# Transformer stack with mixed, stick-breaking and differential attention and feed-forward blocks

A Trainium2 kernel in raw Bass, and a series of changes to it. Each change is traced through the code, then its result is given.

The kernel keeps the activations transposed in `x`, eight blocks of 512 columns, and runs a sequence of norms, projections, attention variants and feed-forward blocks over them. Weights come in by `fetch` on the SP queue and `split` cuts those for `rows` and `cols` into a high and a low part, so that `rows` and `cols` form each of their products from three matmuls into PSUM banks. Each engine has its own instruction list; `mark` attaches a semaphore increment to an instruction and `wait` puts a `wait_ge` in front of a later one. Buffers come from rings (`WB`, `FB`, `RB`, `STB` in SBUF; `MB`, `XB`, `XT`, `OB` over eight banks): `take` asserts that a slot is free, and `empty_after` returns it with the marks that its next writer has to await. `interleave` and `stream` decide the order in which projection steps and attention steps are appended to the lists.

## The inputs

The reference program's inputs, by name, type and shape:

~~~text
x: float32 [1, 512, 1024]
positions: int32 [1, 512]
norm_mix_g: float32 [1, 1024]
w_in: float32 [1, 1024, 7072]
rel_bias: float32 [1, 8, 257]
hgrn_lb_logits: float32 [1, 512]
hgrn_norm_g: float32 [1, 64]
mla_q_norm_g: float32 [1, 256]
mla_kv_norm_g: float32 [1, 128]
mla_w_uq: float32 [1, 256, 768]
mla_w_ukv: float32 [1, 128, 1024]
w_branch: float32 [1, 3, 512, 1024]
w_out: float32 [1, 1024, 1024]
norm_ffn_g: float32 [1, 1024]
w_ff1: float32 [1, 1024, 4096]
w_ff2: float32 [1, 4096, 1024]
final_norm_g: float32 [1024]
positions_2: int32 [1, 512]
attn_norm_2: float32 [2, 1024]
w_in_2: float32 [2, 1024, 3072]
w_out_2: float32 [2, 1024, 1024]
q_norm_2: float32 [1, 64]
k_norm_2: float32 [1, 64]
lambda_q1_2: float32 [1, 64]
lambda_k1_2: float32 [1, 64]
lambda_q2_2: float32 [1, 64]
lambda_k2_2: float32 [1, 64]
sub_norm_2: float32 [1, 128]
ffn_norm_2: float32 [2, 1024]
w_gate_2: float32 [2, 1024, 2816]
w_up_2: float32 [2, 1024, 2816]
w_down_2: float32 [2, 2816, 1024]
~~~

## The kernel

This version passes the check below. Parts that the changes do not touch are left out, as marked.

~~~python
from contextlib import ExitStack
import numpy as np
import concourse.bass as bass
from concourse import mybir
ALU = mybir.AluOpType
ACT = mybir.ActivationFunctionType
F32 = mybir.dt.float32
F32R = mybir.dt.float32r
U32 = mybir.dt.uint32
I32 = mybir.dt.int32
AX = mybir.AxisListType.X
P = 128
T = 512
D = 1024
NEG = -1e30
EPS = 1e-6
LAM_INIT = 0.8 - 0.6 * float(np.exp(-0.3))
CN = ["ident", "onesD", "negU", "negones", "bd64", "ones128",
      "A1", "A2", "A3", "A4", "A5", "A6", "AQ", "AK", "M1", "M2", "M3", "M4", "M5", "M6"]
CX = {"eps": 0, "one": 1, "invA": 2, "invB": 18}
CX.update({n: 26 + i * P for i, n in enumerate(CN)})
NFIRST = 26 + 2 * P
NCONST = 26 + len(CN) * P
def const_array():
    c = np.zeros((P, NCONST), np.float32)
    i = np.arange(P)
    a, b = i[:, None], i[None, :]
    same = a // 64 == b // 64
    def put(n, v):
        c[:, CX[n]:CX[n] + P] = v
    put("ident", a == b)
    put("onesD", 1.0 / D)
    put("negU", -1.0 * (a >= b))
# ... lines 34 to 50 left out
GW = [("mix", 8), ("ffn", 8), ("fin", 8), ("attn0", 8), ("attn1", 8), ("ffn0", 8), ("ffn1", 8),
      ("mq", 2), ("mkv", 1), ("hg", 1), ("sub", 1), ("far", 8), ("qn", 16), ("kn", 16), ("qc", 1), ("kc", 1), ("lam", 256)]
GX = {}
# ... lines 54 to 57 left out
NG = _o
def gains_layout(a):
    def col(v):
        return np.asarray(v, np.float32).reshape(-1, P).T
    def row(v):
        v = np.asarray(v, np.float32).reshape(1, -1)
        return np.broadcast_to(v, (P, v.shape[1]))
    def rest(v):
        v = np.concatenate([np.ones(16, v.dtype), v[16:]])
        return np.concatenate([v, v]).reshape(P, 1)
# ... lines 68 to 85 left out
    def __init__(self, sem, n):
        self.sem, self.n = sem, n
# ... lines 88 to 93 left out
class Engine:
    def __init__(self, sem):
        self.sem, self.n, self.queue, self.passed, self.last = sem, 0, [], {}, None
    def wait(self, *producers):
        for k in marks(producers):
            if self.passed.get(k.sem.name, 0) < k.n:
                self.passed[k.sem.name] = k.n
                self.queue.append(lambda e, k=k: e.wait_ge(k.sem, k.n))
    def go(self, fn):
        self.queue.append(fn)
    def mark(self, fn):
        self.n += 1
        self.queue.append(lambda e: fn(e).then_inc(self.sem, 1))
        return Mark(self.sem, self.n)
    def here(self):
        return Mark(self.sem, self.n)
    def emit(self, e):
# ... lines 111 to 113 left out
    def __init__(self, ring, i):
        self.ring, self.i, self.ap, self.emptied = ring, i, ring.items[i], ring.emptied[i]
    def empty_after(self, *readers):
        self.ring.emptied[self.i] = marks(readers)
        self.ring.order.append(self.i)
# ... lines 119 to 123 left out
    def take(self):
        assert self.order, f"{self.name}: nothing free"
        return Slot(self, self.order.pop(0))
def interleave(main, side, ratio=1.0):
    owed, m, s = 0.0, True, True
    while m or s:
        if m:
            m = next(main, 0) != 0
        owed += ratio
        while s and (owed >= 1 or not m):
            owed -= 1
            s = next(side, 0) != 0
def build(nc, ctx, dram):
    def sem(n):
        return ctx.enter_context(nc.semaphore(n))
    def sb(n, w, dt=F32):
        return ctx.enter_context(nc.sbuf_tensor(n, [P, w], dt))
# ... lines 141 to 144 left out
    C, G = sb("C", NCONST), sb("G", NG)
# ... lines 146 to 148 left out
    RB = Ring("RB", [sb(f"R{i}", 2048, F32R) for i in range(4)])
    FB = Ring("FB", [sb(f"F{i}", 2048) for i in range(9)])
    WB = Ring("WB", [sb(f"W{i}", T) for i in range(8)])
    STB = Ring("STB", [sb(f"st{i}", 8) for i in range(10)])
    misc, pos = sb("misc", 4 * 16 * 2 + 4 * 8 * 2 + 16), sb("posn", 8, I32)
    banks = [ctx.enter_context(nc.psum_tensor(f"ps{i}", [P, T], F32)) for i in range(8)]
    MB, XB, XT, OB = Ring("MB", banks[0:4]), Ring("XB", banks[4:6]), Ring("XT", banks[6:7]), Ring("OB", banks[7:8])
# ... lines 156 to 158 left out
    x_at = [None] * 8
    def on_dve(fn, after=()):
        dve.wait(after)
        return dve.mark(fn)
    def on_act(fn, after=()):
        act.wait(after)
        return act.mark(fn)
    def on_pool(fn, after=()):
        pool.wait(after, pool.here())
        return pool.mark(fn)
    def mm(out, lhsT, rhs, start, stop, after=(), skip=False, count=None):
        pe.wait(after)
        f = pe.mark if (stop if count is None else count) else pe.go
        return f(lambda e: e.matmul(out, lhsT, rhs, start=start, stop=stop, skip_group_check=skip))
    def tr(out, in_, after=()):
        ident = const("ident")
        pe.wait(after)
        return pe.mark(lambda e: e.transpose(out, in_, ident))
    def load(dst, src, name, after=()):
        s = sem(name)
        sp.wait(after)
        sp.go(lambda e: e.dma_start(dst, src).then_inc(s, 16))
        return Mark(s, 16)
    def const(n, w=P):
        return C[:, CX[n]:CX[n] + w]
    def gain(n, i=0, w=1):
        return G[:, GX[n] + i:GX[n] + i + w]
    def activ(out, in_, func, after=(), **k):
        return on_act(lambda e: e.activation(out, in_, func, **k), after)
    def TT(out, a, b, op, after=(), eng="dve"):
        if eng == "pool":
            return on_pool(lambda e: e.tensor_tensor(out, a, b, op), after)
        engines[eng].wait(after)
        return engines[eng].mark(lambda e: e.tensor_tensor(out, a, b, op))
    def TS(out, a, s1, s2, op0, op1, after=()):
        if op1 is None:
            return on_dve(lambda e: e.tensor_scalar(out, a, s1, None, op0), after)
        return on_dve(lambda e: e.tensor_scalar(out, a, s1, s2, op0, op1), after)
    def STT(out, a, s, b, op0, op1, after=()):
        return on_dve(lambda e: e.scalar_tensor_tensor(out=out, in0=a, scalar=s, in1=b, op0=op0, op1=op1), after)
    def copy(out, in_, after=(), eng="dve"):
        if eng == "act":
            return on_act(lambda e: e.copy(out, in_), after)
        if eng == "pool":
            return on_pool(lambda e: e.tensor_copy(out, in_), after)
        engines[eng].wait(after)
        return engines[eng].mark(lambda e: e.tensor_copy(out, in_))
    def fetch(key):
# ... lines 207 to 214 left out
        def go(e):
            src = dram["w"][off:off + P * n].rearrange("(p n) -> p n", p=P)
            return e.dma_start(r.ap[:, 0:n], src).then_inc(sem_, 16)
        sp.wait(r.emptied)
        sp.go(go)
        return r, Mark(sem_, val), n
    def split(key):
        r, landed, n = fetch(key)
        s = whl.take()
        hi, lo = s.ap
        a = copy(hi[:, 0:n], r.ap[:, 0:n], after=[landed, s.emptied], eng="act")
        b = TT(lo[:, 0:n], r.ap[:, 0:n], hi[:, 0:n].bitcast(F32), ALU.subtract, after=[landed, s.emptied, a])
        r.empty_after(a, b)
        split_of[key] = (s, a, b)
    def unit(key):
        if key not in split_of:
            split(key)
        return split_of.pop(key)
    deferred = []
    def defer(n, fn):
        deferred.append([n, fn])
    def deferred_step():
# ... lines 237 to 240 left out
    def stream(units, then=None):
        for i, (key, steps) in enumerate(units):
            u = unit(key)
            nxt = units[i + 1][0] if i + 1 < len(units) else then
            for n, _ in enumerate(steps(u)):
                deferred_step()
                if n == 0 and nxt is not None and nxt not in split_of:
                    split(nxt)
                yield 1
        while deferred:
            deferred.pop(0)[1]()
    def run(units, then=None):
        for _ in stream(units, then):
            pass
    def rows(key, xh, xl, xw, evict):
        _, _, k0, nk, c0, ncol = key
        def steps(u):
            s, a, b = u
            hi = s.ap[0][:, 0:nk * ncol].rearrange("p (k c) -> p k c", k=nk)
            lo = s.ap[1][:, 0:nk * ncol].rearrange("p (k c) -> p k c", k=nk)
            todo = []
            for j in range(ncol // P):
                bk = MB.take()
                cs = slice(j * P, (j + 1) * P)
                for k in range(nk):
                    mm(bk.ap[:], hi[:, k, cs], xh(k), k == 0, False, after=[a, bk.emptied, xw(k)])
                    mm(bk.ap[:], hi[:, k, cs], xl(k), False, False)
                    last = mm(bk.ap[:], lo[:, k, cs], xh(k), False, k == nk - 1, after=b)
                    if k % 2 == 1 and k < nk - 1:
                        yield 1
                todo.append((j, bk, last))
                if j < ncol // P - 1:
                    yield 1
            s.empty_after(last)
            for j, bk, t in todo:
                evict(j, bk, t)
            yield 1
        return (key, steps)
    def joint(first, second):
        (ka, sa), (kb, sb_) = first, second
        def steps(u):
            v = unit(kb)
            ga, gb = sa(u), sb_(v)
            more = True
            while more:
                more = next(ga, 0) != 0
                more = (next(gb, 0) != 0) or more
                if more:
                    yield 1
        return (ka, steps)
    def h_operand():
        return (lambda k: hh[:, k * T:(k + 1) * T], lambda k: hl[:, k * T:(k + 1) * T],
                lambda k: h_parts[k])
    def cols(name, idx, c0, ncol, evict):
        box = {}
        out = []
        for i in range(4):
            key = (name, idx, 2 * i, 2, c0, ncol)
            def steps(u, i=i):
                s, a, b = u
                hi = s.ap[0][:, 0:2 * ncol].rearrange("p (k c) -> p k c", k=2)
                lo = s.ap[1][:, 0:2 * ncol].rearrange("p (k c) -> p k c", k=2)
                if i == 0:
                    box["b"] = [MB.take() for _ in range(4)]
                bks = box["b"]
                last = None
                end = []
                for kk in range(2):
                    k = 2 * i + kk
                    for tt in range(4):
                        o = bks[tt].ap[:, 0:ncol]
                        ts = slice(k * T + tt * P, k * T + tt * P + P)
                        w = ([a, b] if kk == 0 and tt == 0 else []) + (bks[tt].emptied if k == 0 else []) + [h_parts[k]]
                        mm(o, hh[:, ts], hi[:, kk, :], k == 0, False, after=[w])
                        mm(o, hh[:, ts], lo[:, kk, :], False, False)
                        last = mm(o, hl[:, ts], hi[:, kk, :], False, k == 7, count=kk == 1)
                        if k == 7:
                            end.append(last)
                        if tt % 2 == 1 and tt + 4 * kk < 7:
                            yield 1
                s.empty_after(last)
                if i == 3:
                    for tt in range(4):
                        evict(tt, bks[tt], end[tt])
                yield 1
            out.append((key, steps))
        return out
    def parts(hi, lo, src, after=(), eng="dve"):
        a = copy(hi, src, after=after, eng="act")
        b = TT(lo, src, hi.bitcast(F32), ALU.subtract, after=[a, after], eng=eng)
        return a, b
    def square_sum(m, box):
# ... lines 333 to 337 left out
        s = box["w"]
        box["t"] = TT(s.ap[:], s.ap[:], w.ap[:], ALU.add, after=[box["t"], a], eng="dve" if m == 7 else "pool")
        w.empty_after(box["t"])
        if m == 7:
            box["bk"] = OB.take()
            box["t"] = mm(box["bk"].ap[:], const("onesD"), s.ap[:], True, True, after=[box["t"], box["bk"].emptied])
            s.empty_after(box["t"])
    def rstd(out, src, after=(), scale=1.0):
        a = activ(out, src, ACT.Ln, after=after, bias=const("eps", 1)[0:out.shape[0]], scale=scale)
        return activ(out, out, ACT.Exp, after=[a], scale=-0.5), a
    def norm_h(box, gname, wtoks=()):
        r = WB.take()
        t, t0 = rstd(r.ap[:], box["bk"].ap[:], after=[box["t"], r.emptied])
        box["bk"].empty_after(t0)
        last = None
        for m in range(8):
            sl = slice(m * T, (m + 1) * T)
            w = WB.take()
            a = STT(w.ap[:], x[:, sl], gain(gname, m), r.ap[:], ALU.mult, ALU.mult,
                         after=[t, x_at[m], w.emptied])
            pr = parts(hh[:, sl], hl[:, sl], w.ap[:], after=[a, wtoks],
                       eng="pool" if m % 2 else "dve")
            w.empty_after(pr)
            h_parts[m] = list(pr)
            last = a
        r.empty_after(last)
    def norm_from_x(gname, wtoks=()):
        box = {}
        for m in range(0, 8, 2):
            w, v = WB.take(), WB.take()
            a = activ(w.ap[:], x[:, m * T:(m + 1) * T], ACT.Square, after=[x_at[m], w.emptied])
            b = activ(v.ap[:], x[:, (m + 1) * T:(m + 2) * T], ACT.Square, after=[x_at[m + 1], v.emptied])
            a = TT(w.ap[:], w.ap[:], v.ap[:], ALU.add, after=[a, b])
            v.empty_after(a)
            if m == 0:
                box["bk"] = OB.take()
            box["t"] = mm(box["bk"].ap[:], const("onesD"), w.ap[:], m == 0, m == 6, after=[a, box["bk"].emptied], count=True)
            w.empty_after(box["t"])
        norm_h(box, gname, wtoks)
    def sigm(out, src, after=()):
        a = activ(out, src, ACT.Exp, after=after, scale=-1.0)
        b = activ(out, out, ACT.Ln, after=[a], bias=const("one", 1))
        return activ(out, out, ACT.Exp, after=[b], scale=-1.0), a
    def scores(q, k, nk, ready, bias=None):
        b = XB.take()
        S = b.ap[:, 0:nk]
        t = mm(S, q, k, True, True, after=[ready, b.emptied])
        def exps():
            p = WB.take()
            s = STB.take()
            if bias is not None:
                h, near = bias, min(nk, 256)
                BT = x[:, h * 256:(h + 1) * 256]
# ... lines 391 to 412 left out
    def attn(heads, one, v, vw, nv, evict, ahead=1, lag=0):
        PT = FB.take()
        pt = PT.ap[:].rearrange("p (k t) -> p k t", k=4)
        free = [PT.emptied]
        bank = [None]
        def turn(h, qt, p, t, toks):
            b = XT.take()
            for kt in range(qt + 1):
# ... lines 421 to 426 left out
            toks.append(e)
        def pv(h, toks):
            if nv == 128 or h % 2 == 0:
                bank[0] = OB.take()
            bk = bank[0]
            r0 = 0 if nv == 128 else 64 * (h % 2)
            for kt in range(4):
                last = mm(bk.ap[r0:r0 + nv, kt * P:T], v(h, kt), pt[:, kt, kt * P:T], kt == 0, kt == 3,
                               after=[toks, vw(h), bk.emptied])
            free[0] = [last]
            if nv == 128 or h % 2 == 1:
                return evict(h, bk, last)
        toks = {h: [] for h in heads}
        todo = [(h, qt) for h in heads for qt in range(4)]
        queued, exped, ready, ends, after_ends = [], [], [], [], []
        for n in range(len(todo) + 3 + ahead + lag):
            while after_ends:
                after_ends.pop(0)()
            if n < len(todo) and ahead:
                queued.append((todo[n], one(*todo[n])))
            while ends:
                h = ends.pop(0)
                fin = pv(h, toks[h])
                if fin:
                    after_ends.append(fin)
            if len(ready) > lag or (ready and n > len(todo) + ahead):
                h, qt, p, t = ready.pop(0)
                turn(h, qt, p, t, toks[h])
# ... lines 455 to 462 left out
            if exped:
                hq, weights, res = exped.pop(0)
                ready.append(hq + weights(*res))
            if now:
                exped.append(now)
            yield 1
        assert not (queued or exped or ready or ends)
        while after_ends:
            after_ends.pop(0)()
        PT.empty_after(free[0])
    def lend(slots, to=None):
        to = to or XB
        for l in slots:
            to.order.append(len(to.items))
            to.items.append(l.ap)
            to.emptied.append(l.emptied)
        return slots
    def give_back(slots, to=None):
        to = to or XB
        assert len(to.order) == len(to.items)
        for l in reversed(slots):
            to.order.remove(len(to.items) - 1)
            to.items.pop()
            l.empty_after(to.emptied.pop())
    tP = load(pos[:], dram["pos"], "s_p")
    tG = load(G[:], dram["gains"], "s_g")
    tC = load(C[:, 0:NFIRST], dram["consts"][:, 0:NFIRST], "s_c")
    xl = [load(x[:, 2 * i * T:2 * (i + 1) * T], dram["x"][:, 2 * i * T:2 * (i + 1) * T], f"s_x{i}") for i in range(4)]
    x_at[:] = [xl[i // 2] for i in range(8)]
    tz = STB.take()
    for e in ("dve", "act", "pool"):
        copy(tz.ap[:, {"dve": 0, "act": 1, "pool": 2}[e]:][:, 0:1], G[:, 0:1], after=[tC, tG], eng=e)
    wt = WB.take()
    zt = on_dve(lambda e: e.memset(wt.ap[:], 0.0))
    bk = XB.take()
    z = mm(bk.ap[:, 0:P], const("ident"), const("ident"), True, True, after=[tC, tG, zt])
    bk.empty_after(z)
    wt.empty_after(zt)
    cosA, sinA = misc[:, 0:64], misc[:, 64:128]
    cosB, sinB = misc[:, 128:160], misc[:, 160:192]
    nlam = misc[:, 192:193]
    subg = misc[:, 193:194]
    qcol = misc[:, 194:195]
    rope_tok = []
    def rotary(col, inv, n, cos, sin):
        w = WB.take()
        pf = w.ap[:, 0:4]
        ang, kk, r, rc, ad = (w.ap[:, 8 + i * 64:8 + i * 64 + 4 * n] for i in range(5))
        t = copy(pf, pos[:, col:col + 4], after=[tP, w.emptied])
        for tt in range(4):
            a = TS(ang[:, tt * n:(tt + 1) * n], const(inv, n), pf[:, tt:tt + 1], None, ALU.mult, None, after=[t, w.emptied])
        k1 = TS(kk, ang, float(1 / (2 * np.pi)), None, ALU.mult, None, after=[a])
        k2 = TS(kk, kk, 12582912.0, None, ALU.add, None, after=[k1])
        k3 = TS(kk, kk, -12582912.0, None, ALU.add, None, after=[k2])
        c1 = 6.28125
        c2 = float(np.float32(np.round((2 * np.pi - c1) * 2 ** 20) / 2 ** 20))
        c3 = float(2 * np.pi - c1 - c2)
        r1 = STT(r, kk, -c1, ang, ALU.mult, ALU.add, after=[k3])
        r2 = STT(r, kk, -c2, r, ALU.mult, ALU.add, after=[r1])
        r3 = STT(r, kk, -c3, r, ALU.mult, ALU.add, after=[r2])
        r4 = TS(rc, r, float(np.pi / 2), None, ALU.add, None, after=[r3])
        r5 = TS(ad, rc, float(np.pi), float(-2 * np.pi), ALU.is_gt, ALU.mult, after=[r4])
        r6 = TT(rc, rc, ad, ALU.add, after=[r5])
        lim = 3.1415925
        r7 = TS(rc, rc, lim, -lim, ALU.min, ALU.max, after=[r6])
        r8 = TS(r, r, lim, -lim, ALU.min, ALU.max, after=[r6])
        s1 = activ(cos, rc, ACT.Sin, after=[r7])
        s2 = activ(sin, r, ACT.Sin, after=[r8])
        w.empty_after(s1, s2)
        rope_tok.extend([s1, s2])
    rotary(0, "invA", 16, cosA, sinA)
    rotary(4, "invB", 8, cosB, sinB)
    act.go(lambda e: nc.scalar.add_instruction(
        mybir.InstLoadActFuncSet(name=nc.get_next_instruction_name(), act_func_set_id=6)))
    w = WB.take()
    L = G[:, GX["lam"]:GX["lam"] + 256].rearrange("p (a b d) -> p a b d", a=2, b=2)
    a = TT(w.ap[:, 0:128].rearrange("p (a d) -> p a d", a=2), L[:, :, 0, :], L[:, :, 1, :], ALU.mult, after=[tG, w.emptied])
    b = on_dve(lambda e: e.tensor_reduce(w.ap[:, 128:130], w.ap[:, 0:128].rearrange("p (a d) -> p a d", a=2),
                                        AX, ALU.add), after=[a])
    b = activ(w.ap[:, 130:132], w.ap[:, 128:130], ACT.Exp, after=[b])
    b = TT(nlam, w.ap[:, 131:132], w.ap[:, 130:131], ALU.subtract, after=[b])
    tlam = TS(nlam, nlam, -LAM_INIT, None, ALU.add, None, after=[b])
    tqc = TS(qcol, gain("qc"), 0.125, None, ALU.mult, None, after=[tG])
    tsub = TS(subg, gain("sub"), 1.0 - LAM_INIT, None, ALU.mult, None, after=[tG])
    w.empty_after(tlam)
    h_hi, h_lo, h_when = h_operand()
    W_IN = ("w_in", 0)
    def tile4(s):
        return s.ap[:].rearrange("p (a t) -> p a t", a=4)
    def dm_proj(name, idx, c0, dst, toks, post):
        out = []
        for j in range(4):
            def ev(_, bk, t, j=j):
                r = post(dst.ap[:, j * T:(j + 1) * T], bk.ap[:], t)
                bk.empty_after(r[1])
                toks[j] = r[0]
            out.append(rows((name, idx, 0, 8, c0 + j * P, P), h_hi, h_lo, h_when, ev))
        return out
    def post_scale(s):
# ... lines 562 to 564 left out
        return f
    def halves(dst, scale):
        even, odd = dst
        z = [on_pool(lambda e: e.memset(even.ap[64:128, :], 0.0), even.emptied),
             on_pool(lambda e: e.memset(odd.ap[0:64, :], 0.0), odd.emptied)]
        def ev(j, bk, t):
            js = slice(j * T, (j + 1) * T)
            r1 = on_act(lambda e: e.mul(even.ap[0:64, js], bk.ap[0:64, :], scale), after=[t, even.emptied])
            r2 = TS(odd.ap[64:128, js], bk.ap[64:128, :], scale, None, ALU.mult, None, after=[t, odd.emptied])
            bk.empty_after(r1, r2)
            return [r1, r2, z]
        return ev
    def q_proj(name, idx, c0, dst, toks, scale):
        put = halves(dst, scale)
        out = []
        for j in range(4):
            def ev(_, bk, t, j=j):
                toks[j] = put(j, bk, t)
# ... lines 583 to 586 left out
    A_Q, A_K, A_V = (FB.take(), FB.take()), FB.take(), FB.take()
    aq, ak, av = [None] * 4, [None] * 4, [None] * 4
    uA = q_proj(*W_IN, 0, A_Q, aq, 0.125)
    uA += dm_proj(*W_IN, 512, A_K, ak, with_free(post_scale(1.0), A_K))
    def ev_copy(slot, toks):
        def ev(tt, bk, t):
            toks[tt] = copy(slot.ap[:, tt * T:(tt + 1) * T], bk.ap[:], after=[t, slot.emptied], eng="act" if tt % 2 else "dve")
            bk.empty_after(toks[tt])
        return ev
    uA += cols(*W_IN, 1024, 512, ev_copy(A_V, av))
    split(uA[0][0])
    split(uA[1][0])
    tC2 = load(C[:, NFIRST:NCONST], dram["consts"][:, NFIRST:NCONST], "s_c2")
    norm_from_x("mix")
    late["bias"] = load(x[:, 0:2048], dram["bias"], "s_b", after=[h_parts])
    keyB = ("w_in", 0, 0, 8, 1536, P)
    run(uA, keyB)
    pe.wait(tC2)
    dve.wait(tC2)
    B_q = (FB.take(), FB.take())
    B_g = FB.take()
    bq, bg = [None] * 4, [None] * 4
    lf = [None] * 4
    bk_tm = {}
    def ev_f(tt, bk, t):
        z = bk.ap[:]
        w = WB.take()
        o = B_f.ap[:, tt * T:(tt + 1) * T]
        a = TS(w.ap[:], z, -1.0, 30.0, ALU.mult, ALU.min, after=[t, w.emptied])
# ... lines 616 to 649 left out
        uB.append(rows(("w_in", 0, 0, 8, 3072 + j * P, P), h_hi, h_lo, h_when, ev_g))
    bv = [None] * 4
    def y_evict(hi, lo, toks):
        def ev(h, bk, t):
            p = h // 2
            sl = slice((p % 4) * T, (p % 4 + 1) * T)
            r = parts(hi[p // 4].ap[:, sl], lo[p // 4].ap[:, sl], bk.ap[:], after=[t, hi[p // 4].emptied, lo[p // 4].emptied])
            bk.empty_after(r)
            toks[p] = list(r)
        return ev
    yA = (RB.take(), RB.take())
    yAt = [None] * 4
    aq4, ak4, av4 = [tile4(b) for b in A_Q], tile4(A_K), tile4(A_V)
    def oneA(h, qt):
        nk = (qt + 1) * P
# ... lines 665 to 712 left out
    def hgrn():
# ... lines 714 to 735 left out
        SS = FB.take()
        Z = on_pool(lambda e: e.memset(SS.ap[:], 0.0), after=SS.emptied)
# ... lines 738 to 740 left out
        def expo(A, p):
            b = XT.take()
            for tt in range(4):
                t = mm(b.ap[:, tt * P:(tt + 1) * P], f4[:, tt, p * P:(p + 1) * P], const(A), True, True,
                       after=[lf, b.emptied])
            w = WB.take()
            a = activ(w.ap[:], b.ap[:], ACT.Exp, after=[t, w.emptied])
            b.empty_after(a)
            return w, a
# ... lines 750 to 758 left out
        def score(p, lv, ops):
# ... lines 760 to 762 left out
            for hf in range(2):
# ... lines 764 to 770 left out
                b.empty_after(u)
                done.append(u)
            for w in slots:
                w.empty_after(t)
            box["sc"] = done
        def states(p):
            eQ, tE = expo("AQ", p)
            bU = [XB.take(), XB.take()]
            for c in range(7):
                rr = slice(64 * (c % 2), 64 * (c % 2) + 64)
                tU = mm(bU[c % 2].ap[:, (c // 2) * P:(c // 2 + 1) * P], k4[rr, c // 2, p * P:(p + 1) * P],
                        v4[rr, c // 2, p * P:(p + 1) * P], True, True, after=[kd, bv, bU[0].emptied, bU[1].emptied])
            prev = box["used"]
            for c in range(7):
                now = []
                for hf in range(2):
                    rr = slice(64 * hf, 64 * hf + 64)
                    U = bU[c % 2].ap[rr, (c // 2) * P + 64 * hf:(c // 2) * P + 64 * hf + 64]
# ... lines 789 to 800 left out
        def output(p, st):
            eQ, tS, tq = st
            O = OB.take()
# ... lines 804 to 854 left out
    def ev_c(tt, bk, t):
# ... lines 856 to 863 left out
        r2, _ = rstd(s.ap[:, 3:4], s.ap[:, 1:2], after=[b], scale=1.0 / 128)
        u1 = TS(o[:, 0:256], bk.ap[:, 0:256], s.ap[:, 2:3], None, ALU.mult, None, after=[r1, c.emptied])
        u2 = TS(o[:, 256:384], bk.ap[:, 256:384], s.ap[:, 3:4], None, ALU.mult, None, after=[r2, c.emptied])
        u3 = copy(o[:, 384:416], bk.ap[:, 384:416], after=[t, c.emptied])
        bk.empty_after(b, u1, u2, u3)
        w.empty_after(b)
        s.empty_after(u1, u2)
        ct[tt] = [u1, u2, u3]
    uC = cols("w_in", 0, 3584, 416, ev_c)
    interleave(stream(uGA, uC[0][0]), hgrn(), 50 / 48)
    for s in yA:
        s.empty_after(pe.here())
    uGB = gate_up(1, yB, yBt)
    run(uC, uGB[0][0])
    def rot(dst1, dst2, x1, x2, cos, sin, tmp, w, wout):
        a = TT(tmp[0], x1, cos, ALU.mult, after=[w], eng="pool")
        b = TT(tmp[1], x2, sin, ALU.mult, after=[w], eng="pool")
        c = TT(tmp[2], x2, cos, ALU.mult, after=[w], eng="pool")
        d = TT(tmp[3], x1, sin, ALU.mult, after=[w], eng="pool")
        e = TT(dst1, tmp[0], tmp[1], ALU.subtract, after=[a, b, c, d, wout], eng="pool")
        f = TT(dst2, tmp[2], tmp[3], ALU.add, after=[c, d, wout], eng="pool")
        return [e, f]
    def attC():
# ... lines 887 to 907 left out
        V = FB.take()
# ... lines 909 to 911 left out
        for g in range(2):
# ... lines 913 to 976 left out
            kc.empty_after(t)
            def one(h, qt, g=g, qT=qT, kT=kT, qTt=qTt, kTt=kTt):
                hh_ = h - 4 * g
                nk = (qt + 1) * P
                return soft1(qT.ap[0:96, hh_ * T + qt * P:hh_ * T + (qt + 1) * P], kT.ap[0:96, hh_ * T:hh_ * T + nk],
                               nk, [qTt[hh_], kTt[hh_]])
# ... lines 983 to 999 left out
    xr = [load(xs[i].ap[:], dram["x"][:, i * 2048:(i + 1) * 2048], f"s_xr{i}", after=[xs[i].emptied]) for i in range(2)]
    def out_units(name, idx, xh, xl_, xw, nk, k0, after=None, add=None):
        out = []
        ncol = 1024 // nk
        for c0 in range(0, D, ncol):
            def ev(j, bk, t, c0=c0):
                mt = c0 // P + j
                o = x[:, mt * T:(mt + 1) * T]
                if add is None:
                    r = TT(o, bk.ap[:], o, ALU.add, after=[t, x_at[mt]])
                else:
                    r = TT(o, bk.ap[:], add[mt // 4].ap[:, (mt % 4) * T:(mt % 4 + 1) * T], ALU.add, after=[t, xr[mt // 4], x_at[mt]])
                bk.empty_after(r)
                x_at[mt] = [r]
                if after:
                    after(mt)
# ... lines 1016 to 1037 left out
                def ev(_, bk, t, j=j):
                    w, w2 = WB.take(), WB.take()
                    a = activ(w.ap[:], bk.ap[:], ACT.Relu, after=[t, w.emptied])
                    b = STT(w2.ap[:], bk.ap[:], 0.0, w.ap[:], ALU.max, ALU.mult, after=[a, w2.emptied])
                    bk.empty_after(b)
                    w.empty_after(b)
                    sl = slice(j * T, (j + 1) * T)
                    pr = parts(hi.ap[:, sl], lo.ap[:, sl], w2.ap[:], after=[b, hi.emptied, lo.emptied])
                    w2.empty_after(pr)
                    toks[j] = list(pr)
# ... lines 1048 to 1071 left out
    class FF1:
        n = 8
        def first(self, c):
            return ("w_ff1", 0, 0, 8, c * 512, P)
        def __call__(self, c, f=ffn_first()):
# ... lines 1077 to 1084 left out
    ffn(8, ff, "w_ff2", 0, after_stat(box), ("w_in_2", 0, 0, 8, 0, P))
    r = WB.take()
    t, t0 = rstd(r.ap[:], box["bk"].ap[:], after=[box["t"], r.emptied])
    box["bk"].empty_after(t0)
    for i in range(8):
        sl = slice(i * T, (i + 1) * T)
        x_at[i] = [STT(x[:, sl], x[:, sl], gain("fin", i), r.ap[:], ALU.mult, ALU.mult, after=[t, x_at[i]])]
    r.empty_after(x_at)
    norm_from_x("attn0", [pe.here()])
    yS = [(RB.take(), RB.take()), (RB.take(), RB.take())]
    ySt = [None] * 8
    def sb_qk(g):
        q, k = (FB.take(), FB.take()), FB.take()
        qt_, kt_ = [None] * 4, [None] * 4
        u = q_proj("w_in_2", 0, g * 512, q, qt_, 0.125)
        u += dm_proj("w_in_2", 0, 1024 + g * 512, k, kt_, with_free(post_scale(1.0), k))
        return (q, k, qt_, kt_), u
    def sb_v(g):
        v, vt_ = FB.take(), [None] * 4
        return (v, vt_), cols("w_in_2", 0, 2048 + g * 512, 512, ev_copy(v, vt_))
    def earlier(ap, after):
        return on_pool(lambda e: e.affine_select(out=ap, in_=ap, compare_op=ALU.is_gt, fill=0.0, base=0,
                                                 pattern=[[1, P]], channel_multiplier=-1), after)
    def sb_attn(g, qk, vv):
        (q, k, qt_, kt_), (v, vt_) = qk, vv
        q4_, k4_, v4_ = [tile4(b) for b in q], tile4(k), tile4(v)
        LK = FB.take()
        lk = tile4(LK)
        lent = lend([MB.take(), XT.take()])
        box = {"lk": [LK.emptied] * 4, "after": None}
        def first(h, kt):
            n = T - kt * P
            b = XB.take()
# ... lines 1118 to 1125 left out
            return h, kt, b, w, [a, earlier(lk[:, kt, kt * P:(kt + 1) * P], a)]
        def sums(kt, done):
            n = T - kt * P
            if kt == 0:
                return
            later = box["after"] if kt < 3 else None
            r2 = WB.take()
            if later is None:
                tr2 = [copy(r2.ap[:, 0:n], lk[:, kt, kt * P:T], after=[done, r2.emptied], eng="pool")]
            else:
                r, tr_ = later
                tr2 = [copy(r2.ap[:, 0:P], lk[:, kt, kt * P:kt * P + P], after=[done, r2.emptied], eng="pool"),
                       TT(r2.ap[:, P:n], r.ap[:, 0:n - P], lk[:, kt, kt * P + P:T], ALU.add,
                          after=[tr_, done, r2.emptied], eng="pool")]
            box["next"] = (r2, tr2)
        def second(h, kt, b, w, done):
            n = T - kt * P
            z = b.ap[:, 0:n]
            t = mm(z, const("negU"), lk[:, kt, kt * P:T], False, True, after=done, skip=True)
            later = box["after"] if kt < 3 else None
            if later:
                r, tr_ = later
                t = mm(b.ap[:, P:n], const("negones"), r.ap[:, 0:n - P], False, True, after=tr_, skip=True)
            wx = activ(w.ap[:, 0:n], z, ACT.Exp, after=t)
            b.empty_after(wx)
            ws = earlier(w.ap[:, 0:P], wx)
            tr2 = box["next"][1] if kt > 0 else []
            if later:
                r.empty_after(t, tr2)
            box["after"] = box["next"]
            box["lk"][kt] = [t, tr2]
            return h, kt, w, [wx, ws]
        def third(h, kt, w, done):
            if h % 2 == 0 and kt == 3:
                box["O"] = OB.take()
            O = box["O"]
            rr = slice(64 * (h % 2), 64 * (h % 2) + 64)
            t = mm(O.ap[rr, kt * P:T], v4_[:, kt, h * 64:(h + 1) * 64], w.ap[:, 0:T - kt * P], kt == 3, kt == 0,
                   after=[done, vt_, O.emptied], skip=True, count=True)
            w.empty_after(t)
            if h % 2 == 1 and kt == 0:
                y_evict([yS[g][0]], [yS[g][1]], ySh[g])(h, O, t)
        f, m2 = [], []
        for h in range(8):
            for kt in range(3, -1, -1):
                if len(f) > 1:
                    sums(f[0][1], f[0][4])
                f.append(first(h, kt))
                if len(m2) > 1:
                    third(*m2.pop(0))
                if len(f) > 2:
                    m2.append(second(*f.pop(0)))
                yield 1
        while f or m2:
            if m2:
                third(*m2.pop(0))
            if f:
                sums(f[0][1], f[0][4])
                m2.append(second(*f.pop(0)))
            yield 1
        end = [pe.here(), pool.here()]
        for s in (*q, k, v, LK):
            s.empty_after(end)
        give_back(lent)
    ySh = [[None] * 4, [None] * 4]
    qk0, u0 = sb_qk(0)
    vv0, uv = sb_v(0)
# ... lines 1193 to 1203 left out
    class FF2:
        n = 6
        def __init__(self, idx):
            self.idx = idx
        def first(self, c):
            return ("w_gate_2", self.idx, 0, 8, c * 512, P)
        def __call__(self, c):
# ... lines 1211 to 1243 left out
    ffn(6, ff, "w_down_2", 0, after_stat(box), ("w_in_2", 1, 0, 2, 0, 512))
    norm_h(box, "attn1", [pe.here()])
    yD = [(RB.take(), RB.take()), (RB.take(), RB.take())]
    yDt = [[None] * 4, [None] * 4]
    cB = cosB.rearrange("p (t r) -> p t r", t=4)
    sB = sinB.rearrange("p (t r) -> p t r", t=4)
    def diff_qk(c0, gname, gcol, split_heads):
        toks = [None] * 4
        res = [None] * 4
        box = {}
        def ev(tt, bk, t):
            if tt == 0:
                box["src"] = FB.take()
                box["dst"] = (FB.take(), FB.take()) if split_heads else FB.take()
                if split_heads:
                    even, odd = box["dst"]
                    box["z"] = [on_pool(lambda e: e.memset(even.ap[64:128, :], 0.0), even.emptied),
                                on_pool(lambda e: e.memset(odd.ap[0:64, :], 0.0), odd.emptied)]
            src, dst = box["src"], box["dst"]
            o = src.ap[:, tt * T:(tt + 1) * T]
            a0 = copy(o, bk.ap[:], after=[t, src.emptied], eng="act" if tt % 2 else "dve")
            bk.empty_after(a0)
            defer(1 + tt, lambda: norm_and_turn(tt, o, a0, src, dst))
        def norm_and_turn(tt, o, a0, src, dst):
            w, s = WB.take(), STB.take()
            a = activ(w.ap[:], o, ACT.Square, after=[a0, w.emptied])
            b = on_dve(lambda e: e.tensor_reduce(s.ap[:, 0:8], w.ap[:].rearrange("p (g d) -> p g d", g=8), AX, ALU.add),
                      after=[a, s.emptied])
            r, _ = rstd(s.ap[:, 0:8], s.ap[:, 0:8], after=[b], scale=1.0 / 64)
            o3 = o.rearrange("p (g d) -> p g d", g=8)
            u = TT(o3, o3, s.ap[:, 0:8].unsqueeze(2).to_broadcast([P, 8, 64]),
                     ALU.mult, after=[r])
            s.empty_after(u)
            gg = gain(gname, 0, 16).unsqueeze(1).to_broadcast([P, 8, 16])
            u = TT(o3[:, :, 0:16], o3[:, :, 0:16], gg, ALU.mult, after=[u], eng="pool")
            tm = [w.ap[:, 64 * i:64 * i + 64].rearrange("p (g r) -> p g r", g=8) for i in range(4)]
            cb = cB[:, tt, :].unsqueeze(1).to_broadcast([P, 8, 8])
            sb_ = sB[:, tt, :].unsqueeze(1).to_broadcast([P, 8, 8])
            rt = rot(o3[:, :, 0:8], o3[:, :, 8:16], o3[:, :, 0:8], o3[:, :, 8:16], cb, sb_, tm, [u, b, rope_tok], None)
            w.empty_after(rt)
            toks[tt] = [u] + rt
            def turn_head(h):
                if True:
                    bb = XT.take()
                    for t4 in range(4):
                        t_ = tr(bb.ap[:, t4 * P:(t4 + 1) * P], src.ap[:, t4 * T + h * P:t4 * T + (h + 1) * P],
                                  after=[toks[t4], bb.emptied])
                    hs = slice(h * T, (h + 1) * T)
                    if split_heads:
                        even, odd = dst
                        x_ = [on_act(lambda e, hs=hs, bb=bb: e.mul(even.ap[0:64, hs], bb.ap[0:64, :], gcol[0:64]),
                                     after=[t_, even.emptied, tqc]),
                              TS(odd.ap[64:128, hs], bb.ap[64:128, :], gcol[64:128], None, ALU.mult, None,
                                 after=[t_, odd.emptied])]
                        res[h] = x_ + box["z"]
                    else:
                        x_ = res[h] = on_act(lambda e: e.mul(dst.ap[:, hs], bb.ap[:], gcol), after=[t_, dst.emptied])
                    bb.empty_after(x_)
                if h == 3:
                    src.empty_after(t_)
            if tt == 3:
                for h in range(4):
                    defer(5 + 2 * h, lambda h=h: turn_head(h))
        return box, res, cols("w_in_2", 1, c0, 512, ev)
    def diff_proj(g):
        q, qt_, u = diff_qk(g * 512, "qn", qcol, True)
        k, kt_, u2 = diff_qk(1024 + g * 512, "kn", gain("kc"), False)
        v = {}
        vt_ = [None] * 4
        def ev(tt, bk, t):
            if tt == 0:
                v["dst"] = FB.take()
            ev_copy(v["dst"], vt_)(tt, bk, t)
        return (q, k, v, qt_, kt_, vt_), u + u2 + cols("w_in_2", 1, 2048 + g * 512, 512, ev)
    def diff_attn(g, pr):
        q, k, v = (b["dst"] for b in pr[0:3])
        qt_, kt_, vt_ = pr[3:]
        q4_, k4_, v4_ = [tile4(b) for b in q], tile4(k), tile4(v)
        def one(h, qt):
            nk = (qt + 1) * P
            e1, e2 = (scores(q4_[i][:, h, qt * P:(qt + 1) * P], k4_[:, h, 0:nk], nk, [qt_[h], kt_[h]])
# ... lines 1325 to 1338 left out
        def ev(h, bk, t):
            w = WB.take()
            a = activ(w.ap[:], bk.ap[:], ACT.Square, after=[t, w.emptied])
            def finish():
                b = XT.take()
                t2 = mm(b.ap[:], const("ones128"), w.ap[:], True, True, after=[a, b.emptied])
                r, r0 = rstd(w.ap[:], b.ap[:], after=[t2])
                b.empty_after(r0)
                u = STT(w.ap[:], bk.ap[:], subg, w.ap[:], ALU.mult, ALU.mult, after=[r, tsub])
                bk.empty_after(u)
                sl = slice(h * T, (h + 1) * T)
                pr_ = parts(yD[g][0].ap[:, sl], yD[g][1].ap[:, sl], w.ap[:],
                            after=[u, yD[g][0].emptied, yD[g][1].emptied])
                w.empty_after(pr_)
                yDt[g][h] = list(pr_)
            return finish
        lent = lend([MB.take(), MB.take()]) if g == 1 else []
        yield from attn(range(4), one, lambda h, kt: v4_[:, kt, h * P:(h + 1) * P], lambda h: vt_, 128, ev, ahead=g)
        give_back(lent)
        end = pe.here()
        for s in (*q, k, v):
            s.empty_after(end)
# ... lines 1361 to 1375 left out
    def ship(mt):
        sp.wait(x_at[mt])
        sp.go(lambda e: e.dma_start(dram["out"][:, mt * T:(mt + 1) * T], x[:, mt * T:(mt + 1) * T])
              .then_inc(s_out, 16))
    ffn(6, ff, "w_down_2", 1, ship, None)
    sp.wait(Mark(s_out, 8 * 16))
    return engines, keys, size[0]
def emit(nc, ctx, engines):
# ... lines 1384 to 1406 left out
def kernel(**inputs):
# ... lines 1408 to 1412 left out
    def given(name, arr):
        arrays[name] = np.ascontiguousarray(arr)
        return nc.dram_tensor(name, arr.shape, mybir.dt.from_np(arrays[name].dtype), kind="ExternalInput").ap()
# ... lines 1416 to 1418 left out
    dram = {
# ... lines 1420 to 1424 left out
        "out": nc.dram_tensor("out_0", (P, 8 * T), F32, kind="ExternalOutput").ap(),
# ... lines 1426 to 1434 left out
~~~

## The check

Each version is built for the chip and then run in the instruction-level simulator with its race detector on. The run must end, and the outputs must be finite and agree with the reference within bounds. A version can fail by a data race (a PSUM bank conflict among them), a semaphore race, a deadlock, NaN or inf, wrong values, a read of memory that it has not written, or a refusal by the build. The simulator fills memory that was never written with NaN and refuses most reads of bytes that still belong to an earlier tile.

## Change 1, to the kernel above

~~~diff
--- before.py
+++ after.py
@@ -484,25 +484,25 @@
             to.order.remove(len(to.items) - 1)
             to.items.pop()
             l.empty_after(to.emptied.pop())
+    tC = load(C[:], dram["consts"], "s_c")
+    xl = [load(x[:, 4 * i * T:4 * (i + 1) * T], dram["x"][:, 4 * i * T:4 * (i + 1) * T], f"s_x{i}") for i in range(2)]
+    tG = load(G[:], dram["gains"], "s_g")
     tP = load(pos[:], dram["pos"], "s_p")
-    tG = load(G[:], dram["gains"], "s_g")
-    tC = load(C[:, 0:NFIRST], dram["consts"][:, 0:NFIRST], "s_c")
-    xl = [load(x[:, 2 * i * T:2 * (i + 1) * T], dram["x"][:, 2 * i * T:2 * (i + 1) * T], f"s_x{i}") for i in range(4)]
-    x_at[:] = [xl[i // 2] for i in range(8)]
+    x_at[:] = [xl[i // 4] for i in range(8)]
     tz = STB.take()
     for e in ("dve", "act", "pool"):
         copy(tz.ap[:, {"dve": 0, "act": 1, "pool": 2}[e]:][:, 0:1], G[:, 0:1], after=[tC, tG], eng=e)
     wt = WB.take()
     zt = on_dve(lambda e: e.memset(wt.ap[:], 0.0))
     bk = XB.take()
-    z = mm(bk.ap[:, 0:P], const("ident"), const("ident"), True, True, after=[tC, tG, zt])
+    z = mm(bk.ap[:, 0:P], const("ident"), C[:, 0:P], True, True, after=[tC, tG, zt])
     bk.empty_after(z)
     wt.empty_after(zt)
     cosA, sinA = misc[:, 0:64], misc[:, 64:128]
     cosB, sinB = misc[:, 128:160], misc[:, 160:192]
     nlam = misc[:, 192:193]
     subg = misc[:, 193:194]
-    qcol = misc[:, 194:195]
+    qcol = gain("qc")
     rope_tok = []
     def rotary(col, inv, n, cos, sin):
         w = WB.take()
~~~

The change loads all of C in one DMA first, loads x in two pieces, gives the warm-up matmul C[:, 0:P] as its right operand, and makes qcol the gain("qc") column itself. Two things are to be checked: whether the remaining s_c2 load of C[:, NFIRST:NCONST] is ordered against the s_c load of the same columns, and whether tqc's write through qcol leaves every reader of gain("qc") the value it needs.

`load` creates its own semaphore, calls `sp.wait(after)` and queues the `dma_start`. The new `tC` load writes all of `C`, 26 + 20 * 128 = 2586 columns. The kept `tC2` load writes columns 282 to 2585 a second time, and its `after` is the empty default. Between the two, SP queues two loads of `x`, then `G`, `pos` and the fetches of two splits, which wait only on `r.emptied`. No SP wait names `tC`.

Being on one queue does not order them. The Trainium skill ("DMA: Bandwidth & Descriptors") states that data descriptors carry no barrier, so a later one may finish its write before an earlier one. The two writes of 2304 columns of `C` are therefore an unsynchronized pair, which the race detector refuses. Both bring the same bytes from `dram["consts"]`, so a chip would hold the same constants either way.

`tqc` reads the `qc` column of `G` and writes it back times 0.125, once. The printed users take it as `qcol`, and the Activation read waits for `tqc`. That place holds; the run falls at `C`.

Verdict: it fails with a data race.

Result: the version failed with a data race.

~~~text
RaceCondition: Single-core race (core 0)
WRITE(C) without proper synchronization with prior op WRITE(C) that updates s_c to 16, but this WRITE only waited on s_c >= 0. Both are SDMA packets (numbered per (queue, engine) ring, over the whole run, in the order their producers registered them): prior is packets on HWDGE queue of SP (qSPDynamicHW) engines 0,1,2,3,4,5,6,7,8,9,10,11,12,13,14,15 (#0 on engine 0); current is packets on HWDGE queue of SP (qSPDynamicHW) engines 0,1,2,3,4,5,6,7,8,9,10,11,12,13,14,15 (#7 on engine 0): same ring (engine 0), but no packet from #0 up to (not including) #7 carries DMB or WB, and a bit on the later p [cut]
[cut]
~~~

## Change 2, to the kernel above

~~~diff
--- before.py
+++ after.py
@@ -1149,10 +1149,20 @@
             wx = activ(w.ap[:, 0:n], z, ACT.Exp, after=t)
             b.empty_after(wx)
             ws = earlier(w.ap[:, 0:P], wx)
-            tr2 = box["next"][1] if kt > 0 else []
-            if later:
-                r.empty_after(t, tr2)
-            box["after"] = box["next"]
+            if kt > 0:
+                r2 = WB.take()
+                if later is None:
+                    tr2 = [copy(r2.ap[:, 0:n], lk[:, kt, kt * P:T], after=[done, r2.emptied], eng="pool")]
+                else:
+                    tr2 = [copy(r2.ap[:, 0:P], lk[:, kt, kt * P:kt * P + P], after=[done, r2.emptied], eng="pool"),
+                           TT(r2.ap[:, P:n], r.ap[:, 0:n - P], lk[:, kt, kt * P + P:T], ALU.add,
+                              after=[tr_, done, r2.emptied], eng="pool")]
+                box["after"] = (r2, tr2)
+                if later:
+                    r.empty_after(t, tr2)
+            else:
+                r.empty_after(t)
+                tr2 = []
             box["lk"][kt] = [t, tr2]
             return h, kt, w, [wx, ws]
         def third(h, kt, w, done):
@@ -1168,8 +1178,6 @@
         f, m2 = [], []
         for h in range(8):
             for kt in range(3, -1, -1):
-                if len(f) > 1:
-                    sums(f[0][1], f[0][4])
                 f.append(first(h, kt))
                 if len(m2) > 1:
                     third(*m2.pop(0))
@@ -1180,7 +1188,6 @@
             if m2:
                 third(*m2.pop(0))
             if f:
-                sums(f[0][1], f[0][4])
                 m2.append(second(*f.pop(0)))
             yield 1
         end = [pe.here(), pool.here()]
~~~

The change drops the calls to sums in sb_attn and builds the running sum r2 inside second, after the Exp and the masking of w. Two things are to be checked: whether box["after"] gives each kt below 3 its own head's sum with every WB slot released exactly once, and whether box["lk"][kt] covers the Pool reads of lk before first overwrites that block.

`second` runs per head with kt = 3, 2, 1, 0. At kt = 3 `later` is None and `r2` receives a copy of 128 columns of `lk`. At kt = 2 and 1 `r, tr_` is the preceding kt's slot; the new `r2` takes one block of `lk` plus `r.ap[:, 0:n - P]` added to the rest, 256 and then 384 columns. At kt = 0 only the `negones` matmul reads `r`. The stale pair left in `box["after"]` is ignored by the next head, because kt = 3 sets `later` to None.

A head takes three WB slots for the sums. They are released at kt = 2 and 1 by `r.empty_after(t, tr2)`, covering the PE and Pool readers, and at kt = 0 by `r.empty_after(t)`. Each goes back once, and at most two are held together, as with `sums` before.

The Pool reads of `lk` are marked in `tr2`; the `negU` read has a PE count no higher than `t`. `box["lk"][kt] = [t, tr2]` holds both. `second` runs two steps after its `first`, and the next head's `first` for that kt four steps after, so the entry exists by then. Every wait names a mark already made, so no circle of waits arises.

Verdict: it passes the check.

Result: the version passed the check.

## Change 3, to the kernel above

~~~diff
--- before.py
+++ after.py
@@ -1247,7 +1247,7 @@
     yDt = [[None] * 4, [None] * 4]
     cB = cosB.rearrange("p (t r) -> p t r", t=4)
     sB = sinB.rearrange("p (t r) -> p t r", t=4)
-    def diff_qk(c0, gname, gcol, split_heads):
+    def diff_qk(c0, gname, scale, gcol, split_heads):
         toks = [None] * 4
         res = [None] * 4
         box = {}
@@ -1292,8 +1292,8 @@
                     if split_heads:
                         even, odd = dst
                         x_ = [on_act(lambda e, hs=hs, bb=bb: e.mul(even.ap[0:64, hs], bb.ap[0:64, :], gcol[0:64]),
-                                     after=[t_, even.emptied, tqc]),
-                              TS(odd.ap[64:128, hs], bb.ap[64:128, :], gcol[64:128], None, ALU.mult, None,
+                                     after=[t_, even.emptied]),
+                              TS(odd.ap[64:128, hs], bb.ap[64:128, :], gcol[64:128], scale, ALU.mult, ALU.mult,
                                  after=[t_, odd.emptied])]
                         res[h] = x_ + box["z"]
                     else:
@@ -1306,8 +1306,8 @@
                     defer(5 + 2 * h, lambda h=h: turn_head(h))
         return box, res, cols("w_in_2", 1, c0, 512, ev)
     def diff_proj(g):
-        q, qt_, u = diff_qk(g * 512, "qn", qcol, True)
-        k, kt_, u2 = diff_qk(1024 + g * 512, "kn", gain("kc"), False)
+        q, qt_, u = diff_qk(g * 512, "qn", 0.125, qcol, True)
+        k, kt_, u2 = diff_qk(1024 + g * 512, "kn", 1.0, gain("kc"), False)
         v = {}
         vt_ = [None] * 4
         def ev(tt, bk, t):
~~~

The change gives diff_qk a scale argument, multiplies the odd half by it after gcol, and drops tqc from the even half's waits. Two things are to be checked: whether the even and odd halves of q each carry the factor 0.125 exactly once, given what tqc stores in qcol, and whether the Activation read of qcol is still ordered after tqc.

`tqc = TS(qcol, gain("qc"), 0.125, None, ALU.mult, None, after=[tG])` is still in place, so `qcol` already holds the gain times 0.125. `diff_proj` passes this `qcol` as `gcol` together with `scale` 0.125. The even half is `e.mul(..., gcol[0:64])`, which applies the factor once. The odd half is now a `tensor_scalar` with `gcol[64:128]` and then `scale`, both `ALU.mult`, so it carries 0.125 * 0.125 = 1/64.

`diff_attn` makes `e1` from `q4_[0]`, the even half, and `e2` from `q4_[1]`, the odd half. The second set of scores is thus one eighth of what it has to be. Its weights come out too flat, and `yD` and everything after it are wrong.

The order on `qcol` is intact without `tqc` in the list. `norm_from_x("mix")` is queued after `tqc`; in its `norm_h` the Activation copies wait for the DVE marks of `STT`, whose counts on the DVE semaphore are higher than that of `tqc`. No race arises; the values of the odd half are at fault.

Verdict: it gives wrong values.

Result: the version gave wrong values.

~~~text
output 0 (1, 512, 1024): relative error 9.712e-02 (under 2e-2 is asked for); farthest at (0, 427, 154): 13.972816467285156 for 0.9994621276855469
~~~

## Change 4, to the kernel above

~~~diff
--- before.py
+++ after.py
@@ -17,10 +17,12 @@
 LAM_INIT = 0.8 - 0.6 * float(np.exp(-0.3))
 CN = ["ident", "onesD", "negU", "negones", "bd64", "ones128",
       "A1", "A2", "A3", "A4", "A5", "A6", "AQ", "AK", "M1", "M2", "M3", "M4", "M5", "M6"]
-CX = {"eps": 0, "one": 1, "invA": 2, "invB": 18}
-CX.update({n: 26 + i * P for i, n in enumerate(CN)})
-NFIRST = 26 + 2 * P
-NCONST = 26 + len(CN) * P
+CX = {n: i * P for i, n in enumerate(CN)}
+CX["eps"] = len(CN) * P
+CX["one"] = CX["eps"] + 1
+CX["invA"] = CX["eps"] + 2
+CX["invB"] = CX["invA"] + 16
+NCONST = CX["invB"] + 8
 def const_array():
     c = np.zeros((P, NCONST), np.float32)
     i = np.arange(P)
@@ -276,18 +278,6 @@
                 evict(j, bk, t)
             yield 1
         return (key, steps)
-    def joint(first, second):
-        (ka, sa), (kb, sb_) = first, second
-        def steps(u):
-            v = unit(kb)
-            ga, gb = sa(u), sb_(v)
-            more = True
-            while more:
-                more = next(ga, 0) != 0
-                more = (next(gb, 0) != 0) or more
-                if more:
-                    yield 1
-        return (ka, steps)
     def h_operand():
         return (lambda k: hh[:, k * T:(k + 1) * T], lambda k: hl[:, k * T:(k + 1) * T],
                 lambda k: h_parts[k])
@@ -484,25 +474,25 @@
             to.order.remove(len(to.items) - 1)
             to.items.pop()
             l.empty_after(to.emptied.pop())
+    tC = load(C[:], dram["consts"], "s_c")
+    xl = [load(x[:, 4 * i * T:4 * (i + 1) * T], dram["x"][:, 4 * i * T:4 * (i + 1) * T], f"s_x{i}") for i in range(2)]
+    tG = load(G[:], dram["gains"], "s_g")
     tP = load(pos[:], dram["pos"], "s_p")
-    tG = load(G[:], dram["gains"], "s_g")
-    tC = load(C[:, 0:NFIRST], dram["consts"][:, 0:NFIRST], "s_c")
-    xl = [load(x[:, 2 * i * T:2 * (i + 1) * T], dram["x"][:, 2 * i * T:2 * (i + 1) * T], f"s_x{i}") for i in range(4)]
-    x_at[:] = [xl[i // 2] for i in range(8)]
+    x_at[:] = [xl[i // 4] for i in range(8)]
     tz = STB.take()
     for e in ("dve", "act", "pool"):
         copy(tz.ap[:, {"dve": 0, "act": 1, "pool": 2}[e]:][:, 0:1], G[:, 0:1], after=[tC, tG], eng=e)
     wt = WB.take()
     zt = on_dve(lambda e: e.memset(wt.ap[:], 0.0))
     bk = XB.take()
-    z = mm(bk.ap[:, 0:P], const("ident"), const("ident"), True, True, after=[tC, tG, zt])
+    z = mm(bk.ap[:, 0:P], const("ident"), C[:, 0:P], True, True, after=[tC, tG, zt])
     bk.empty_after(z)
     wt.empty_after(zt)
     cosA, sinA = misc[:, 0:64], misc[:, 64:128]
     cosB, sinB = misc[:, 128:160], misc[:, 160:192]
     nlam = misc[:, 192:193]
     subg = misc[:, 193:194]
-    qcol = misc[:, 194:195]
+    qcol = gain("qc")
     rope_tok = []
     def rotary(col, inv, n, cos, sin):
         w = WB.take()
@@ -542,7 +532,6 @@
     b = activ(w.ap[:, 130:132], w.ap[:, 128:130], ACT.Exp, after=[b])
     b = TT(nlam, w.ap[:, 131:132], w.ap[:, 130:131], ALU.subtract, after=[b])
     tlam = TS(nlam, nlam, -LAM_INIT, None, ALU.add, None, after=[b])
-    tqc = TS(qcol, gain("qc"), 0.125, None, ALU.mult, None, after=[tG])
     tsub = TS(subg, gain("sub"), 1.0 - LAM_INIT, None, ALU.mult, None, after=[tG])
     w.empty_after(tlam)
     h_hi, h_lo, h_when = h_operand()
@@ -595,14 +584,10 @@
         return ev
     uA += cols(*W_IN, 1024, 512, ev_copy(A_V, av))
     split(uA[0][0])
-    split(uA[1][0])
-    tC2 = load(C[:, NFIRST:NCONST], dram["consts"][:, NFIRST:NCONST], "s_c2")
     norm_from_x("mix")
     late["bias"] = load(x[:, 0:2048], dram["bias"], "s_b", after=[h_parts])
     keyB = ("w_in", 0, 0, 8, 1536, P)
     run(uA, keyB)
-    pe.wait(tC2)
-    dve.wait(tC2)
     B_q = (FB.take(), FB.take())
     B_g = FB.take()
     bq, bg = [None] * 4, [None] * 4
@@ -870,7 +855,9 @@
         s.empty_after(u1, u2)
         ct[tt] = [u1, u2, u3]
     uC = cols("w_in", 0, 3584, 416, ev_c)
+    lentB = lend([MB.take(), MB.take()])
     interleave(stream(uGA, uC[0][0]), hgrn(), 50 / 48)
+    give_back(lentB)
     for s in yA:
         s.empty_after(pe.here())
     uGB = gate_up(1, yB, yBt)
@@ -1247,7 +1234,7 @@
     yDt = [[None] * 4, [None] * 4]
     cB = cosB.rearrange("p (t r) -> p t r", t=4)
     sB = sinB.rearrange("p (t r) -> p t r", t=4)
-    def diff_qk(c0, gname, gcol, split_heads):
+    def diff_qk(c0, gname, scale, gcol, split_heads):
         toks = [None] * 4
         res = [None] * 4
         box = {}
@@ -1292,8 +1279,8 @@
                     if split_heads:
                         even, odd = dst
                         x_ = [on_act(lambda e, hs=hs, bb=bb: e.mul(even.ap[0:64, hs], bb.ap[0:64, :], gcol[0:64]),
-                                     after=[t_, even.emptied, tqc]),
-                              TS(odd.ap[64:128, hs], bb.ap[64:128, :], gcol[64:128], None, ALU.mult, None,
+                                     after=[t_, even.emptied]),
+                              TS(odd.ap[64:128, hs], bb.ap[64:128, :], gcol[64:128], scale, ALU.mult, ALU.mult,
                                  after=[t_, odd.emptied])]
                         res[h] = x_ + box["z"]
                     else:
@@ -1306,8 +1293,8 @@
                     defer(5 + 2 * h, lambda h=h: turn_head(h))
         return box, res, cols("w_in_2", 1, c0, 512, ev)
     def diff_proj(g):
-        q, qt_, u = diff_qk(g * 512, "qn", qcol, True)
-        k, kt_, u2 = diff_qk(1024 + g * 512, "kn", gain("kc"), False)
+        q, qt_, u = diff_qk(g * 512, "qn", 0.125, qcol, True)
+        k, kt_, u2 = diff_qk(1024 + g * 512, "kn", 1.0, gain("kc"), False)
         v = {}
         vt_ = [None] * 4
         def ev(tt, bk, t):
~~~

The change reorders C and loads it in one DMA, replaces tqc by a scale argument in diff_qk, removes joint, and lends two MB banks to XB around hgrn. Two things are to be checked: whether both the even and odd halves of q receive the factor 0.125, and whether uGA can run on the remaining MB banks with every XB slot free at give_back(lentB).

`qcol = gain("qc")` now names the unscaled column, and the `tqc` line that multiplied by 0.125 is gone. In `turn_head` the odd half is `TS(odd.ap[64:128, hs], bb.ap[64:128, :], gcol[64:128], scale, ALU.mult, ALU.mult, ...)`, so it receives the gain and then 0.125. The even half is `e.mul(even.ap[0:64, hs], bb.ap[0:64, :], gcol[0:64])`, a line in which `scale` does not occur. The k side has `gain("kc")` alone and supplies no such factor.

The even half of q is therefore 1 / 0.125 = 8 times too large. `diff_attn` forms `e1` from `q4_[0]`, so the first of each head's two score sets is eight times too large as well. Its weights are far too sharp, and `yD` and the output are wrong.

The lending changes no arithmetic. `lend` makes XB four banks and leaves two in MB, and `stream(uGA, uC[0][0])` only splits the key of `uC`, so no `cols` unit of `uC`, with its four `MB.take()`, runs inside. The bank that holds a product does not alter its value, and the even half stays wrong.

Verdict: it gives wrong values.

Result: the version gave wrong values.

~~~text
output 0 (1, 512, 1024): relative error 1.063e-01 (under 2e-2 is asked for); farthest at (0, 431, 16): -22.321237564086914 for 3.8673181533813477
~~~
